# A change to a kernel

A Trainium2 kernel in raw Bass. Each change is traced through the code before it is run; then its result is given, and at the end why.

## The inputs

From the reference program:

~~~python
D_MODEL = 1024
BATCH = 1
SEQ = 512
DEPTH = 1
N_META = 16
BLOCK = 128
MLA_HEADS = 8
QK_NOPE = 64
QK_ROPE = 32
V_HEAD = 64
Q_LORA = 256
KV_LORA = 128
ROPE_THETA = 10000.0
MLA_WIDTH = MLA_HEADS * V_HEAD
CONV_CH = 512
CONV_K = 31
CONV_WIDTH = CONV_CH
MIX_WIDTH = MLA_WIDTH + CONV_WIDTH
IN_COLS = 2 * CONV_CH + Q_LORA + KV_LORA + QK_ROPE
N_KEYS = 128
N_EXPERTS = N_KEYS * N_KEYS
PEER_HEADS = 8
PEER_DK = 128
PEER_DK_HALF = PEER_DK // 2
PEER_TOPK = 16
PEER_CHUNK = 128
NORM_EPS = 1e-6
DEPTH_2 = 2
N_A_LAYERS = DEPTH_2 // 2
N_B_LAYERS = DEPTH_2 - N_A_LAYERS
CONV_WIDTH_2 = 3
FFN_HIDDEN = -(-8 * D_MODEL // (3 * 256)) * 256
N_HEADS = 16
N_KV_GROUPS = 4
HEADS_PER_GROUP = N_HEADS // N_KV_GROUPS
HEAD_DIM = 64
L_CMP = 32
D_CMP = 16
L_SLC = 64
N_SEL = 16
WINDOW = 512
CMP_HIDDEN = 256
Q_BLOCK = 64
N_KV_SETS = 6
RMS_EPS = 1e-5
NEG_INF = -1e30
FORCE_BONUS = 1e4
_drawn_inputs = setup_inputs
def setup_inputs(seed=0):
    out = dict(first_inputs(seed))
    for name, value in second_inputs(seed + 1).items():
        if name != "x":
            out[name + "_2"] = value
    return out
def setup_inputs(seed=0):
    import zlib
    import numpy as np
    out = dict(_drawn_inputs(seed))
    spreads = {}
    factors = {'g_q': 3.397,
     'b_conv_ln': 3.054,
     'g_out_attn': 3.25,
     'g_out_conv': 3.24,
     'g_ffn_norm': 7.147,
     'kv_norm_2': 8.0,
     'cmp_pe_k_2': 22.827,
     'cmp_pe_v_2': 60.604,
     'b_norm_2': 8.0,
     'f_norm_2': 3.506}
    for name, (base, spread) in spreads.items():
        noise = np.random.default_rng([zlib.crc32(name.encode()), seed]).standard_normal(out[name].shape)
        drawn = base * np.exp(spread * noise) if base else spread * noise
        out[name] = __import__('jax').numpy.asarray(drawn.astype(out[name].dtype))
    for name, factor in factors.items():
        out[name] = (out[name] * factor).astype(out[name].dtype)
    return out
~~~

## The kernel

This version passes the check below. Parts that the changes do not touch are left out, as marked.

~~~python
from contextlib import ExitStack
import numpy as np
import concourse.bass as bass
from concourse import mybir
F32 = mybir.dt.float32
F32R = mybir.dt.float32r
F16 = mybir.dt.float16
U32 = mybir.dt.uint32
ALU = mybir.AluOpType
ACT = mybir.ActivationFunctionType
AX = mybir.AxisListType.X
P = 128
# ... lines 13 to 29 left out
NK = 128
# ... lines 31 to 69 left out
class Kit:
    def __init__(self, nc, t, ctx):
# ... lines 72 to 79 left out
        self.stored = ctx.enter_context(nc.semaphore("output_stored"))
# ... lines 81 to 86 left out
class Stage:
# ... lines 88 to 99 left out
    def sb(self, name, shape, dt=F32):
        return self.ctx.enter_context(self.nc.sbuf_tensor(f"{self.name}_{name}", shape, dt))
    def banks(self, n=8):
        return self.ctx.enter_context(self.nc.psum_tensor(f"{self.name}_psum", [P, n, 512], F32))
# ... lines 104 to 106 left out
class SplitRing:
# ... lines 108 to 121 left out
    def load_to(self, sp, m):
        for n in range(self.n_loaded, min(m, len(self.tiles))):
            w = self.tiles[n]
            if n >= self.n:
                sp.wait_ge(self.split, n - self.n + 1)
            sp.dma_start(self.buf[:, n % self.n, 0:w.shape[1]], w).then_inc(self.into[n % self.n], 16)
        self.n_loaded = max(self.n_loaded, min(m, len(self.tiles)))
    def load_all(self, sp):
        self.load_to(sp, len(self.tiles))
    def round_to(self, act, m):
        for n in range(self.n_rounded, min(m, len(self.tiles))):
            c = self.tiles[n].shape[1]
            act.wait_ge(self.into[n % self.n], 16 * (n // self.n + 1))
            if n >= self.pairs:
                act.wait_ge(self.done, n - self.pairs + 1)
            act.activation(self.hi[:, n % self.pairs, 0:c], self.buf[:, n % self.n, 0:c], ACT.Copy).then_inc(self.rounded, 1)
        self.n_rounded = max(self.n_rounded, min(m, len(self.tiles)))
# ... lines 139 to 154 left out
class SplitLinear:
    def __init__(self, st, slots, tiles, name="lin"):
# ... lines 157 to 167 left out
    def run(self, pe, only=None):
        for n, x in enumerate(self.tiles):
            if only is not None and not only(n):
                continue
            whi, wlo = self.ring.take(pe, n)
# ... lines 173 to 195 left out
def rounding(lin, act, key):
    n = lin.index[key]
    lin.ring.round_to(act, n + 2)
    there = lin.arrived(act, key)
    lin.ring.round_to(act, n + 3)
    return there
def split_linear(st, slots, tiles, ring_slots, cols, weights):
    lin = SplitLinear(st, slots, tiles)
    lin.ring = SplitRing(st, "w", ring_slots, cols, weights, lin.done)
# ... lines 205 to 328 left out
def front(kit, out):
    nc, t = kit.nc, kit.t
    with Stage(kit, "front") as st:
# ... lines 332 to 366 left out
        lin = split_linear(st, two_bank_slots(ps, 0, 3), tiles, 3, D,
                           pieces(t["w_ab"], 2 * CT, D) + pieces(t["w_ckv"], 1, D) + [t["w_krope"][:, :]]
                           + pieces(t["w_cq"], 2, D) + pieces(t["w_uq"], 8, 2 * P))
# ... lines 370 to 378 left out
        with nc.Block() as block:
            @block.sync
            def _(sp):
# ... lines 382 to 385 left out
                lin.ring.load_first(sp)
# ... lines 387 to 391 left out
                lin.ring.load_all(sp)
# ... lines 393 to 421 left out
            def _(act):
                mix.on_act(act, lambda: lin.ring.round_to(act, 2))
# ... lines 424 to 450 left out
                lin.ring.round_to(act, len(tiles))
# ... lines 452 to 467 left out
            def _(pool):
                pool.memset(kit.ones[:, :], 1.0).then_inc(kit.made, 1)
                pool.memset(conv_in[:, :, 0:CK - 1], 0.0).then_inc(padded, 1)
                lin.ring.split_all(pool)
# ... lines 472 to 731 left out
QB = 32
QUAD = 4
def peer(kit, io):
    nc, t = kit.nc, kit.t
    NS = 2 * PH
    U0, V0 = 2 * DT, 2 * DT + NK
    with Stage(kit, "peer") as st:
# ... lines 739 to 744 left out
        keys = at("keys", 0, [P, PH, NK])
        qT = at("qT", 4096, [P, PH, SEQ])
        sc = at("scores", 20480, [P, NS, NK])
        rest = at("rest", 28672, [P, NS, NK])
# ... lines 749 to 754 left out
        ab = at("ab", 44032, [P, 4, PH * TOPK], U32)
        abf = at("abf", 46080, [P, 4, PH * TOPK])
        second = at("second", 48128, [P, PH * TOPK])
        ab16 = at("ab16", 48640, [P, 2, TOPK, PH], F16)
        three = at("three", 49152, [P, 3, PH * TOPK])
        tot = at("tot", 50688, [P, PH])
        places = at("places", 50720, [P, TOPK, TOPK * PH], F16)
        left = rest[:, :, :].rearrange("p (h a) n -> p h (a n)", a=2)[:, :, 0:NCAND]
        eq = at("eq", 28672, [P, 2, TOPK, TOPK * PH], F16)
        normed = (at("fn_sq", 20480, [P, 2, SEQ]), at("fn_rs", 24576, [P, SEQ]), at("fn_tmp", 28672, [P, 3, SEQ]))
        GQ = at("gates", 0, [P, 2, SEQ // QB, QUAD, QB])
        Wf = at("w", 20480, [P, 2, SEQ])
        WS = 3
        Ws = Split(at("w_hi", 24576, [P, WS, SEQ], F32R), at("w_lo", 30720, [P, WS, SEQ], F32R))
        AS = 3
        A = at("act_in", 36864, [P, AS, SEQ])
        shared = nc.sbuf_base
        room = st.sb("room", [P, 2 * CT * SEQ * 2])
        mix = Split(nc.alloc_sbuf_tensor_at("peer_mix_hi", [P, 2 * CT, SEQ], F32R, offset=shared),
                    nc.alloc_sbuf_tensor_at("peer_mix_lo", [P, 2 * CT, SEQ], F32R, offset=shared + 2 * CT * SEQ * 4))
        Gs = nc.alloc_sbuf_tensor_at("peer_gates_out", [P, 2, NK, QB], F32, offset=shared)
        O2 = nc.alloc_sbuf_tensor_at("peer_second_hot", [P, 2, HB, NK], F16, offset=io["mixT_at"])
        O1 = nc.alloc_sbuf_tensor_at("peer_first_hot", [P, 2, 2, HB, NK], F16, offset=io["mixT_at"] + 2 * HB * NK * 2)
        iota = st.sb("iota", [P, NK], F16)
        Ao = st.sb("act_out", [P, AS, SEQ])
        a_dram = nc.dram_tensor("peer_act", (NK * P, SEQ), F32, kind="Internal").ap()
        g_dram = nc.dram_tensor("peer_gate", (NK // QUAD * P, SEQ * QUAD), F32, kind="Internal").ap()
        mix_split = st.sem("mix_split")
        side = st.sem("side_loaded")
        hsum = st.sem("residual_added")
        q_copied = st.sem("q_copied")
        scored = st.sem("scored")
        s_copied = st.sem("s_copied")
        s_used = st.sem("s_used")
        shifted = st.sem("shifted")
        exped = st.sem("exped")
        ready = st.sem("gates_ready")
        turned = st.sem("turned")
        taken = st.sem("turned_copied")
        hot = st.sem("hot_made")
        gated = st.sem("gates_summed")
        gcopied = st.sem("gates_copied")
        g_stored = [st.sem(f"gates_stored{i}") for i in range(2)]
        g_in = [st.sem(f"gates_in{i}") for i in range(2)]
        gelued = st.sem("gelued")
        a_stored = [st.sem(f"act_stored{i}") for i in range(AS)]
        a_in = [st.sem(f"act_in{i}") for i in range(AS)]
        weighed = st.sem("weighed")
        w_hi, w_lo = st.sem("w_rounded"), st.sem("w_split")
        odone = st.sem("second_done")
        oadded = st.sem("second_added")
        own_sem = st.sem("vector_steps")
        fn = Norm(st, "fn", lambda j: kit.real(j), None, DT, SEQ, EPS1,
                  lambda j: kit.gain("g_ffn_norm", j), ps[:, 4:5, :], 1, need=(hsum, lambda j: j + 1),
                  bufs=normed, split=(xn, lambda j: (slice(None), j)))
        tiles = [tile(("o", n), lambda k: [mix.pair(slice(None), k)], need=(mix_split, lambda k: k + 1)) for n in range(DT)]
        tiles += [tile(("q", n), lambda k: [xn.pair(slice(None), k)], need=(fn.out, lambda k: k + 1))
                  for n in range(DT)]
        lin = SplitLinear(st, one_bank_slots(ps, 0, 4), tiles)
        lin.ring = SplitRing(st, "wt", 3, D, pieces(t["w_out"], DT, D) + pieces(t["peer_wq"], DT, D)
                             + pieces(t["peer_uT"], NK, D) + pieces(t["peer_v"], NK, D), lin.done, 3)
        NB = P // HB
        PER = HB // 4
        TURN = 13
        def scores_at(c):
            for j in range(ST):
                first = SLOTS * j - 4 if j else 0
                if first <= c < first + 2:
                    return j, c - first
            return None
        def turn_at(c):
            return c // SLOTS if c % SLOTS == TURN and c // SLOTS < ST else None
        def block_at(c):
            j, b = divmod(c - TURN - 1, SLOTS)
            return j * NB + b if 0 <= j < ST and b < NB else None
        with nc.Block() as block:
            @block.sync
            def _(sp):
                lin.ring.load_to(sp, 3)
                sp.dma_start(keys[:, :, :], t["peer_keys"].rearrange("p (h n) -> p h n", h=PH)).then_inc(side, 16)
# ... lines 835 to 850 stand in the diff
                        n = c - 1
                        sp.wait_ge(gelued, n + 1)
                        sp.dma_start(a_dram[n * P:(n + 1) * P, :], Ao[:, n % AS, :]).then_inc(a_stored[n % AS], 16)
                    b = block_at(c - 1)
                    if b is not None and (b + 1) % (QB // HB) == 0:
                        s = b // (QB // HB)
                        sp.wait_ge(gcopied, PER * (b + 1))
                        sp.dma_start(g_dram.rearrange("(q p) (j x) -> p q j x", p=P, j=SEQ // QB)[:, :, s, :],
                                     Gs[:, s % 2, :, :].rearrange("p (q i) t -> p q (i t)", i=QUAD))\
                            .then_inc(g_stored[s % 2], 16)
                    if c == NK - 6:
# ... lines 862 to 878 stand in the diff
                lin.ring.split_all(pool)
            @block.tensor
            def _(pe):
                lin.run(pe, lambda n: n < DT)
                fn.on_pe(pe)
                lin.run(pe, lambda n: n >= DT)
                pe.wait_ge(side, 48)
                pe.wait_ge(q_copied, DT)
                def score(j, half):
                    pe.wait_ge(s_copied, 4 * j + 2 * half)
                    for h in range(PH):
                        lo = half * (P // 2)
                        mm = pe.matmul(ps[:, 4 + h // 4, (h % 4) * NK:(h % 4 + 1) * NK],
                                       qT[lo:lo + P // 2, h, j * P:(j + 1) * P], keys[lo:lo + P // 2, h, :],
                                       start=True, stop=True)
                    mm.then_inc(scored, 1)
                def turn(j):
                    pe.wait_ge(ready, j + 1)
                    if j:
                        pe.wait_ge(taken, 4 * j)
                    for i in range(3):
                        mm = pe.transpose(ps[:, 6, i * P:(i + 1) * P], three[:, i, :], kit.ident[:, :])
                    mm.then_inc(turned, 1)
                def gate_block(b):
                    pe.wait_ge(hot, 3 * HB * (b + 1))
                    for i in range(HB):
                        m = PER * b + i // 4
                        if i % 4 == 0 and m >= 2:
                            pe.wait_ge(gcopied, m - 1)
                        for piece in range(2):
                            mm = pe.matmul(ps[:, 2 + m % 2, (i % 4) * NK:(i % 4 + 1) * NK], O2[:, b % 2, i, :],
                                           O1[:, b % 2, piece, i, :], start=(piece == 0), stop=(piece == 1))
                        if i % 4 == 3:
                            mm.then_inc(gated, 1)
                for c in range(NK):
                    if scores_at(c) is not None:
                        score(*scores_at(c))
                    if turn_at(c) is not None:
                        turn(turn_at(c))
                    if block_at(c) is not None:
                        gate_block(block_at(c))
                    whi, wlo = lin.ring.take(pe, U0 + c)
                    if c >= 2:
                        pe.wait_ge(gelued, c - 1)
                    for k in range(DT):
                        p = slice(k * P, (k + 1) * P)
                        mm = product(pe, ps[:, c % 2, :], (whi[:, p], wlo[:, p]), xn.pair(slice(None), k),
                                     k == 0, k == DT - 1)
                    mm.then_inc(lin.done, 1)
                pe.wait_ge(gelued, NK)
                pe.wait_ge(gcopied, SEQ // 4)
                pe.wait_ge(taken, 4 * ST)
                for n in range(NK):
                    whi, wlo = lin.ring.take(pe, V0 + n)
                    pe.wait_ge(w_lo, n + 1)
                    for d in range(DT):
                        p = slice(d * P, (d + 1) * P)
                        mm = product(pe, ps[:, d, :], (whi[:, p], wlo[:, p]), Ws.pair(slice(None), n % WS),
                                     n == 0, n == NK - 1)
                        if n == NK - 1:
                            mm.then_inc(odone, 1)
                    if n < NK - 1:
                        mm.then_inc(lin.done, 1)
            @block.scalar
            def _(act):
                lin.ring.round_to(act, DT)
                fn.on_act(act, lambda: lin.ring.round_to(act, DT + 3))
                for n in range(DT):
                    slot, free = rounding(lin, act, ("q", n))
                    act.activation(qT[:, n, :], slot[:, 0, :], ACT.Copy).then_inc(q_copied, 1)
                    act.wait_ge(q_copied, n + 1)
                    act.nop().then_inc(free, 1)
                def keep_scores(j, half):
                    act.wait_ge(scored, 2 * j + half + 1)
                    if j:
                        act.wait_ge(s_used, j)
                    for i in range(2):
                        act.activation(sc[:, :, :].rearrange("p (h a) n -> p h a n", a=2)[:, 4 * i:4 * i + 4, half, :],
                                       ps[:, 4 + i, :].rearrange("p (h n) -> p h n", h=4), ACT.Copy).then_inc(s_copied, 1)
                def keep_gates(b):
                    s, at0 = divmod(b * HB, QB)
                    if s >= 2:
                        act.wait_ge(g_stored[s % 2], 16 * (s // 2))
                    for i in range(PER):
                        m = PER * b + i
                        act.wait_ge(gated, m + 1)
                        act.activation(Gs[:, s % 2, :, at0 + 4 * i:at0 + 4 * i + 4],
                                       ps[:, 2 + m % 2, :].rearrange("p (t n) -> p n t", n=NK), ACT.Copy).then_inc(gcopied, 1)
                for c in range(NK):
                    if scores_at(c) is not None:
                        keep_scores(*scores_at(c))
                    if block_at(c) is not None:
                        keep_gates(block_at(c))
                    lin.ring.round_to(act, U0 + c + 3)
                    if c % SLOTS == TURN - 4 and c // SLOTS < ST:
                        act.wait_ge(shifted, c // SLOTS + 1)
                        act.activation(tops[:, :, :], tops[:, :, :], ACT.Exp).then_inc(exped, 1)
                    if c >= AS:
# ... lines 977 to 983 stand in the diff
                mix.write_all(dve, own, io["mixT"], DT, mix_split)
                for n in range(DT):
                    slot, free = lin.arrived(dve, ("o", n))
                    dve.tensor_tensor(kit.real(n), kit.real(n), slot[:, 0, :], ALU.add).then_inc(hsum, 1)
                    dve.wait_ge(hsum, n + 1)
                    dve.nop().then_inc(free, 1)
                fn.on_dve(dve, own)
                dve.wait_ge(side, 48)
                svf = sv[:, :, :, :].rearrange("p h a k -> p (h a) k")
                def hots(b):
                    if b >= 2:
                        dve.wait_ge(gated, PER * (b - 1))
                    for i in range(HB):
                        n = b * HB + i
                        dve.tensor_scalar(O2[:, b % 2, i, :], iota[:, :], idx[:, 1, n:n + 1], None,
                                          ALU.is_equal).then_inc(hot, 1)
                        for piece in range(2):
                            dve.tensor_scalar(O1[:, b % 2, piece, i, :], iota[:, :], idx[:, 0, n:n + 1],
                                              gate[:, piece, n:n + 1], ALU.is_equal, ALU.mult).then_inc(hot, 1)
                for j in range(ST):
                    dve.wait_ge(s_copied, 4 * (j + 1))
                    for i in range(NS):
                        own.step(dve.max(svf[:, i, 0:8], sc[:, i, :]))
                    own.wait()
                    for i in range(NS):
                        own.step(dve.max_index(si[:, i, 0:8], svf[:, i, 0:8], sc[:, i, :]))
                        own.step(dve.match_replace(rest[:, i, :], svf[:, i, 0:8], sc[:, i, :], -3e38))
                    own.wait()
                    dve.nop().then_inc(s_used, 1)
                    for i in range(NS):
                        own.step(dve.max(svf[:, i, 8:16], rest[:, i, :]))
                    own.wait()
                    for i in range(NS):
                        own.step(dve.max_index(si[:, i, 8:16], svf[:, i, 8:16], rest[:, i, :]))
                    own.wait()
                    own.step(dve.tensor_copy(sif[:, :, :, :].rearrange("p i a h -> p h i a"),
                                             si[:, :, :].rearrange("p (h i) a -> p h i a", i=2)))
                    for c0, c1, a0, a1, b in ((0, TOP4 * TOPK, 0, TOP4, TOPK), (TOP4 * TOPK, NCAND, TOP4, TOPK, TOP4)):
                        own.step(dve.tensor_tensor(
                            cand[:, :, c0:c1].rearrange("p h (a b) -> p h a b", b=b),
                            sv[:, :, 0, a0:a1].unsqueeze(3).to_broadcast([P, PH, a1 - a0, b]),
                            sv[:, :, 1, 0:b].unsqueeze(2).to_broadcast([P, PH, a1 - a0, b]), ALU.add))
                    own.wait()
                    for h in range(PH):
                        own.step(dve.max(tops[:, h, 0:8], cand[:, h, :]))
                    own.wait()
                    for h in range(PH):
                        own.step(dve.max_index(sel[:, h, 0:8], tops[:, h, 0:8], cand[:, h, :]))
                        own.step(dve.match_replace(left[:, h, :], tops[:, h, 0:8], cand[:, h, :], -3e38))
                    own.wait()
                    for h in range(PH):
                        own.step(dve.max(tops[:, h, 8:16], left[:, h, :]))
                    own.wait()
                    for h in range(PH):
                        own.step(dve.max_index(sel[:, h, 8:16], tops[:, h, 8:16], left[:, h, :]))
                    own.step(dve.tensor_copy(tot[:, :], tops[:, :, 0]))
                    own.wait()
                    dve.tensor_tensor(tops[:, :, :], tops[:, :, :], tot[:, :].unsqueeze(2).to_broadcast([P, PH, TOPK]),
                                      ALU.subtract).then_inc(shifted, 1)
                    picked = sel[:, :, :].rearrange("p h k -> p (h k)")
                    for i, (amount, op) in enumerate(((4, ALU.logical_shift_right), (15, ALU.bitwise_and),
                                                      (2, ALU.logical_shift_right), (3, ALU.bitwise_and))):
                        own.step(dve.tensor_scalar(ab[:, i, :], picked, amount, None, op))
                    own.wait()
                    own.link(dve.tensor_copy(abf[:, :, :], ab[:, :, :]))
                    own.step(dve.tensor_scalar(second[:, :], abf[:, 0, :], float(TOP4), None, ALU.is_ge))
                    own.step(dve.tensor_scalar(abf[:, 2, :], abf[:, 2, :], float(TOP4 - TOPK), None, ALU.add))
                    own.wait()
                    own.link(dve.tensor_tensor(abf[:, 2:4, :], abf[:, 2:4, :], abf[:, 0:2, :], ALU.subtract))
                    own.link(dve.tensor_tensor(abf[:, 2:4, :], abf[:, 2:4, :],
                                               second[:, :].unsqueeze(1).to_broadcast([P, 2, PH * TOPK]), ALU.mult))
                    own.link(dve.tensor_tensor(ab16[:, :, :, :].rearrange("p i k h -> p i h k"),
                                               abf[:, 0:2, :].rearrange("p i (h k) -> p i h k", h=PH),
                                               abf[:, 2:4, :].rearrange("p i (h k) -> p i h k", h=PH), ALU.add))
                    for i in range(2):
                        own.step(dve.tensor_tensor(
                            eq[:, i, :, :], ab16[:, i, :, :].rearrange("p k h -> p (k h)").unsqueeze(1)
                            .to_broadcast([P, TOPK, TOPK * PH]), places[:, :, :], ALU.is_equal))
                    own.wait()
                    for i in range(2):
# ... lines 1064 to 1088 left out
                for n in range(NK):
                    q, i = divmod(n, QUAD)
                    dve.wait_ge(a_in[n % AS], 16 * (n // AS + 1))
                    dve.wait_ge(g_in[q % 2], 16 * (q // 2 + 1))
# ... lines 1093 to 1095 left out
                    dve.scalar_tensor_tensor(out=x.rearrange("p (j t) -> p j t", t=QB), in0=GQ[:, q % 2, :, i, :],
                                             scalar=1.0 / GSCALE, in1=A[:, n % AS, :].rearrange("p (j t) -> p j t", t=QB),
                                             op0=ALU.mult, op1=ALU.mult).then_inc(weighed, 1)
                    if n >= WS:
                        dve.wait_ge(lin.done, V0 + n - WS + 1)
                    dve.wait_ge(weighed, n + 1)
# ... lines 1102 to 1108 left out
def short(kit):
    nc, t = kit.nc, kit.t
    with Stage(kit, "short") as st:
# ... lines 1112 to 1129 left out
        lin = split_linear(st, one_bank_slots(ps, 0, 7), tiles, 4, D,
                           pieces(t["a_w_in"], 3 * DT, D) + pieces(t["a_w_out"], DT, D))
        with nc.Block() as block:
            @block.sync
            def _(sp):
                lin.ring.load_all(sp)
            @block.gpsimd
            def _(pool):
                pool.memset(cv[:, :, 0:2], 0.0).then_inc(padded, 1)
                lin.ring.split_all(pool)
# ... lines 1140 to 1146 left out
            def _(act):
                gf.on_act(act)
                an.on_act(act, lambda: lin.ring.round_to(act, 2))
# ... lines 1150 to 1156 left out
                lin.ring.round_to(act, len(tiles))
# ... lines 1158 to 1183 left out
def ffn(kit, layer, final=None):
    nc, t = kit.nc, kit.t
    with Stage(kit, f"ffn{layer}") as st:
# ... lines 1187 to 1198 left out
        own_sem, stored = st.sem("vector_steps"), kit.stored
# ... lines 1200 to 1213 left out
        lin = split_linear(st, one_bank_slots(ps, 0, 7), tiles, 3, half, pieces(gu, 2 * FT, D) + halves)
        with nc.Block() as block:
            @block.sync
            def _(sp):
                lin.ring.load_all(sp)
                if last is not None:
                    for j in range(DT):
                        sp.wait_ge(last.out, j + 1)
                        sp.dma_start(final[j * P:(j + 1) * P, :], kit.real(j)).then_inc(stored, 16)
                    sp.wait_ge(stored, 16 * DT)
            @block.gpsimd
            def _(pool):
                lin.ring.split_all(pool)
# ... lines 1227 to 1233 left out
            def _(act):
                fn.on_act(act, lambda: lin.ring.round_to(act, 2))
# ... lines 1236 to 1242 left out
                lin.ring.round_to(act, len(tiles))
# ... lines 1244 to 1267 left out
def nsa_in(kit, io):
    nc, t = kit.nc, kit.t
    with Stage(kit, "nsain") as st:
# ... lines 1271 to 1311 left out
        lin = split_linear(st, one_bank_slots(ps, 0, 4), tiles, 3, D,
                           pieces(t["w_kraw"], 8, D) + [t["w_v2"][:, i * D:(i + 1) * D] for i in range(DT // 2)]
                           + pieces(t["w_q2"], DT, D) + [t["w_gate2"][:, :]])
        own_sem = st.sem("vector_steps")
        act_sem = st.sem("scalar_steps")
        with nc.Block() as block:
            @block.sync
            def _(sp):
                lin.ring.load_first(sp)
# ... lines 1321 to 1331 left out
                lin.ring.load_all(sp)
# ... lines 1333 to 1363 left out
            def _(pool):
                lin.ring.split_all(pool)
            @block.scalar
            def _(act):
                own = Count(act, act_sem)
                kn.on_act(act, lambda: lin.ring.round_to(act, 2))
# ... lines 1370 to 1472 left out
def nsa_out(kit, io):
    nc, t = kit.nc, kit.t
    with Stage(kit, "nsaout") as st:
# ... lines 1476 to 1478 left out
        lin = split_linear(st, one_bank_slots(ps, 0, 6),
                           [tile(("o", n), lambda k: [attn.pair(slice(None), k)], need=(split, lambda k: k + 1))
                            for n in range(DT)], 4, D, pieces(t["b_w_o"], DT, D))
        added, own_sem = st.sem("added"), st.sem("vector_steps")
        with nc.Block() as block:
            @block.sync
            def _(sp):
                lin.ring.load_all(sp)
            @block.gpsimd
            def _(pool):
                lin.ring.split_all(pool)
            @block.scalar
            def _(act):
                lin.ring.round_to(act, DT)
# ... lines 1493 to 1559 left out
def constants():
# ... lines 1561 to 1572 left out
    return {
# ... lines 1574 to 1579 left out
        "c_iota": np.tile(np.arange(NK).astype(np.float16), (P, 1)),
# ... lines 1581 to 1588 left out
def lay_out(i):
# ... lines 1590 to 1611 left out
    a["peer_keys"] = i["peer_keys"][0].transpose(1, 3, 0, 2).reshape(P, PH * NK)
    a["peer_uT"] = i["peer_u"][0].reshape(NK, P, DT, P).transpose(0, 3, 2, 1).reshape(NK * P, D)
# ... lines 1614 to 1652 left out
~~~

## The check

Each version is built for the chip and then run in the instruction-level simulator with its race detector on. The run must end, and the outputs must be finite and agree with the reference within bounds. A version can fail by a data race, a semaphore race, a deadlock, NaN or inf, wrong values, a read of memory that it has not written, or a refusal by the build. The simulator fills memory that was never written with NaN and refuses most reads of bytes that still belong to an earlier tile.

## Change 1, to the kernel above

~~~diff
--- before.py
+++ after.py
@@ -835,16 +835,6 @@
                 sp.dma_start(places[:, :, :], t["c_places"].rearrange("p (a n) -> p a n", a=TOPK)).then_inc(side, 16)
                 sp.dma_start(iota[:, :], t["c_iota"]).then_inc(side, 16)
                 lin.ring.load_to(sp, U0 + 5)
-                stored = 0
-                def load_gates(q):
-                    if q >= 2:
-                        sp.wait_ge(weighed, QUAD * (q - 1))
-                    sp.dma_start(GQ[:, q % 2, :, :, :].rearrange("p j i t -> p (j i t)"),
-                                 g_dram[q * P:(q + 1) * P, :]).then_inc(g_in[q % 2], 16)
-                def load_act(n):
-                    if n >= AS:
-                        sp.wait_ge(weighed, n - AS + 1)
-                    sp.dma_start(A[:, n % AS, :], a_dram[n * P:(n + 1) * P, :]).then_inc(a_in[n % AS], 16)
                 for c in range(NK + 1):
                     lin.ring.load_to(sp, U0 + c + 6)
                     if c:
@@ -862,17 +852,13 @@
                         for i in range(2):
                             sp.wait_ge(g_stored[i], 16 * (SEQ // QB // 2))
                         for q in range(2):
-                            load_gates(q)
+                            sp.dma_start(GQ[:, q, :, :, :].rearrange("p j i t -> p (j i t)"),
+                                         g_dram[q * P:(q + 1) * P, :]).then_inc(g_in[q], 16)
                         for n in range(AS):
                             sp.wait_ge(a_stored[n], 16)
-                            load_act(n)
+                            sp.dma_start(A[:, n, :], a_dram[n * P:(n + 1) * P, :]).then_inc(a_in[n], 16)
                 for i in range(AS):
                     sp.wait_ge(a_stored[i], 16 * len(range(i, NK, AS)))
-                for n in range(AS, NK):
-                    load_act(n)
-                    if n % QUAD == QUAD - 2 and 2 <= n // QUAD + 1 < NK // QUAD:
-                        load_gates(n // QUAD + 1)
-                    lin.ring.load_to(sp, V0 + n)
                 lin.ring.load_all(sp)
             @block.gpsimd
             def _(pool):
@@ -977,7 +963,22 @@
                         act.wait_ge(a_stored[c % AS], 16 * (c // AS))
                     act.wait_ge(lin.done, U0 + c + 1)
                     act.activation(Ao[:, c % AS, :], ps[:, c % 2, :], ACT.Gelu).then_inc(gelued, 1)
-                lin.ring.round_to(act, V0 + NK)
+                for i in range(AS):
+                    act.wait_ge(a_stored[i], 16 * len(range(i, NK, AS)))
+                def load_gates(q):
+                    act.wait_ge(weighed, QUAD * (q - 1))
+                    act.dma_start(GQ[:, q % 2, :, :, :].rearrange("p j i t -> p (j i t)"),
+                                 g_dram[q * P:(q + 1) * P, :]).then_inc(g_in[q % 2], 16)
+                def load_act(n):
+                    act.wait_ge(weighed, n - AS + 1)
+                    act.dma_start(A[:, n % AS, :], a_dram[n * P:(n + 1) * P, :]).then_inc(a_in[n % AS], 16)
+                for n in range(NK):
+                    lin.ring.round_to(act, V0 + n + 1)
+                    if n + AS < NK:
+                        load_act(n + AS)
+                    q = n // QUAD + 2
+                    if n % QUAD == QUAD - 1 and q < NK // QUAD:
+                        load_gates(q)
             @block.vector
             def _(dve):
                 own = Count(dve, own_sem)
~~~

### Trace

1. The hunks, in order.
   - Hunk 1 deletes `stored = 0` and SP's helpers `load_gates` and `load_act`, with their `weighed` waits.
   - Hunk 2 inlines the first loads (`GQ` halves 0 and 1, `A` slots 0 to 2, semaphores `g_in`, `a_in`). It also deletes SP's loop over `n in range(AS, NK)`, including its `load_to(sp, V0 + n)`. SP's final `a_stored` waits and `load_all` stay.
   - Hunk 3 is on ACT, after the loop over c. `lin.ring.round_to(act, V0 + NK)` is replaced by three `a_stored` waits, then a loop over n that rounds tile `V0 + n`, issues `load_act(n + AS)`, and every fourth trip issues `load_gates(q)`.

2. Constants. D = 1024 and P = 128 give DT = 8, so U0 = 16. NK = 128, so V0 = 144. The weight list has 8 + 8 + 128 + 128 = 272 tiles. AS = WS = 3, QUAD = 4, QB = 32, SEQ = 512.

3. Hunk 2's first loads. For q = 0, 1 and n = 0, 1, 2 the deleted helpers took no `weighed` wait, and q % 2 = q, n % AS = n. The inlined DMAs therefore have the same destinations, sources and semaphores, and the `g_stored` and `a_stored` waits before them remain.

4. Hunk 3, buffer reuse. `load_act(n + AS)` waits `weighed >= n + 1`, so trip n = 0 loads row 3 into slot 0 after row 0 has been consumed. Trip 124 loads row 127 into slot 1 after `weighed >= 125`, and row 124 is the former occupant of slot 1. `load_gates(q)` at n = 3 has q = 2 and waits `weighed >= 4`, which covers rows 0 to 3, the users of half 0. At n = 119, q = 31 and the wait is 120; at n = 123, q = 32 is skipped. Every row 3..127 and quad 2..31 is loaded once, and slot reuse is ordered.

5. Does ACT's read of `g_dram` follow the stores? ACT's own waits in `keep_gates` reach only 16 * 7 = 112 of 128 on each `g_stored`. However, `weighed >= 4` comes after DVE's wait on `g_in`. The DMA that raises `g_in` was issued by SP after `sp.wait_ge(g_stored[i], 16 * (SEQ // QB // 2))`, which is 128. The chain orders the gate stores before the read. For `a_dram`, ACT itself waits for the full counts 43, 43 and 42 times 16.

6. Legality. A plain DMA from the ACT queue is HWDGE by the Trainium skill's DMA page, which names SP and ACT as its issuers. The operands are the same SBUF and DRAM patterns as before.

7. Does ACT, now blocking on `a_stored`, cut off something SP needs first? SP's loop runs c = 0..128. Each trip begins with `lin.ring.load_to(sp, U0 + c + 6)`, and only afterwards stores row c - 1. In `load_to`, tile n waits `sp.wait_ge(self.split, n - self.n + 1)`. The ring is built with `SplitRing(st, "wt", 3, D, ..., lin.done, 3)`. The constructor is left out, but `split_linear` passes `ring_slots` in the third place, and both small integers here are 3, so whichever of them is the buffer count, it reads 3.

8. First trips as a check of that count. At c = 0, `load_to(sp, 22)` ends with tile 21, which waits `split >= 19`, meaning tile 18 has been split. ACT at c = 0 calls `round_to(act, 19)`, which rounds tile 18. SP's load and ACT's rounding fit exactly, with no margin.

   In the middle, c = 60: tile 81 needs `split >= 79`; ACT at c = 60 rounds to 79, which includes tile 78. The same exact fit holds.

9. Last trips. At SP c = 127, `load_to(sp, 149)` loads tile 148, which needs `split >= 146`. ACT at c = 127 calls `round_to(act, 146)`, rounding tile 145, and Pool can then split it. Tile 145 with three pairs waits `done >= 143`, which ACT already observed at c = 126 (`U0 + 127`). SP passes and stores row 126.

   At SP c = 128, `load_to(sp, 150)` must load tile 149, which needs `split >= 147`, so tile 146 must be split. Only after that call does SP reach `n = c - 1` = 127, wait for `gelued` 128 and store row 127.

10. Who rounds tile 146? ACT's c loop ends with tiles 0..145 rounded. Tile 146 = V0 + 2 is rounded at n = 2 of the new loop, through `round_to(act, V0 + 3)`. Ahead of that loop stands `act.wait_ge(a_stored[i], 16 * len(range(i, NK, AS)))`. For i = 1 the count is 43, and the 43rd store is row 1 + 42 * 3 = 127.

    So ACT waits for the store of row 127, SP issues that store only after loading tile 149, that load waits for Pool's split of tile 146, and Pool's split needs ACT's rounding of 146.

11. Does another instruction break the cycle? Pool runs only `split_all`, which follows the rounded tiles. `load_to` is the only printed loader, and SP's earlier calls end at tile 148 (c = 127), so tile 149 is not loaded before. Even without the a_stored order, `load_act(3)` and PE could not help, because ACT's queue is in order and stops at the wait for i = 1.

    The old code had `round_to(act, V0 + NK)` directly after the loop. Tile 146 there waited `done >= 144` under three pairs, which PE reaches at c = 127, so the old kernel ran on.

12. The steady state of the new loop, had it been reached. Trip n waits `weighed >= n + 1`, which needs DVE past row n - 1 and hence `done >= V0 + n - 3`. Tiles to V0 + n are already rounded, so no second cycle shows in the printed lines.

13. Weighing. Addresses, slot reuse and DRAM ordering close. The cycle SP tile 149 → Pool split 146 → ACT round 146 → ACT `a_stored[1]` → SP store of row 127 holds on every schedule, since each link is a wait in a queue's program order. It rests on a ring of three buffers, which the exact fit in step 8 supports. The forecast is a hang after the last Gelu.

Verdict before the run: it deadlocks (chance of passing: 4 in 100).

### Result

The version deadlocked.

~~~text
DeadlockException: Deadlock detected!
simulate(): machine quiescent with 17 timeline(s) still parked — deadlock:
  core 0 I-13763: parked on SemWait { wait: SyncWait { sync_type: semaphore, id: 127, ant_name: Some("peer_act_stored1"), wait_mode: sem_ge_imm, wait_value: Some(688), wait_reg: None }, receive_overhead_ns: 4 }
  core 0 I-16899: parked on SemWait { wait: SyncWait { sync_type: semaphore, id: 129, ant_name: Some("peer_act_in0"), wait_mode: sem_ge_imm, wait_value: Some(32), wait_reg: None }, receive_overhead_ns: 11 }
  core 0 I-3218: parked on SemWait { wait: SyncWait { sync_type: semaphore, id: 152, ant_name: Some("peer_wt_split"), wait_mode: sem_ge_imm, wait_value: Some(147), wait_reg: None }, receive_overhead_ns: 0 }
  core 0 I-3763: parked on SemWait { wait: SyncWait { sync_type: semaphore, id: 151, ant_name: Some("peer_wt_rounded"), wait_mode: sem_ge_imm, wait_value: Some(147), wait_reg: None }, receive_overhead_ns: 35 }
[cut]
~~~

## Trying a fix

Step 10 found this cycle: `peer_act_stored1` 688 is ACT's wait, `peer_wt_split` 147 SP's, `peer_wt_rounded` 147 Pool's; DVE's `peer_act_in0` 32 follows. The message is cut. Tile 146 must be rounded before ACT's `a_stored` waits, as in the old order.

~~~diff
--- before.py
+++ after.py
@@ -964,4 +964,5 @@
                     act.wait_ge(lin.done, U0 + c + 1)
                     act.activation(Ao[:, c % AS, :], ps[:, c % 2, :], ACT.Gelu).then_inc(gelued, 1)
+                lin.ring.round_to(act, V0 + 3)
                 for i in range(AS):
                     act.wait_ge(a_stored[i], 16 * len(range(i, NK, AS)))
~~~

Tile 146, already loaded, waits for `done` 144 with the likely three pairs, and ACT saw 144 before its last Gelu. Pool can then split it, SP loads tile 149 and stores row 127. The loop's first three `round_to` calls become empty; tile 147 waits for `done` 145, which needs only row 0. The remaining risk is a race that the hang hid, since `a_in` and `g_in` are now raised from two queues, though the `weighed` waits order those increments. Chance of passing: 88 in 100.

The patched version passed the check.

The run confirms that rounding tile 146 ahead of the `a_stored` waits ends the hang, and that raising `a_in` and `g_in` from two queues passes the race detector; the patched version was not run on a chip. The patch cures the fault and keeps the reloads on ACT's queue. It gives up no part of the change: row 3's load still follows the store of row 127. The three pairs are a guess at left-out lines.

## Why change 1 failed

The rule is in the code: a queue blocked at a wait cannot supply a later step on which that wait depends. Before the change SP itself held the full `a_stored` waits, after its own last store, while ACT ran straight from the last Gelu into `round_to(act, V0 + NK)`. The failing code's waits would hang a chip too (not run).

The trace in hindsight. The forecast was right, and steps 8 to 10 decided it. Step 11 is false in one clause: "Even without the a_stored order, `load_act(3)` and PE could not help". Without the waits up front, ACT would pass trips 0 and 1, whose loads need `weighed` 1 and 2 from rows already loaded, and would round tile 146 at n = 2. The ring size of three in step 7 was inferred past a left-out constructor; the parked 147 for tile 149 supports it. Pool's order in `split_all` was also left out, and its parked wait on 147 agrees. The patched version showed no second fault.

To carry over. When a wait moves to another engine's queue, check whether any increment that it needs depends, directly or through other queues, on work which that same queue does only after it.
